# A change to a kernel

A Trainium2 kernel in raw Bass. Each change is traced through the code before it is run; then its result is given, and at the end why.

## The inputs

From the reference program:

~~~python
D_MODEL = 1024
BATCH = 1
SEQ = 512
DEPTH = 1
N_BRANCH = 4
D_MIX = D_MODEL // N_BRANCH
HEAD_A = 64
H_A = D_MIX // HEAD_A
LORA_W = 32
LORA_A = 32
LORA_V = 32
LORA_G = 64
LNX_EPS = 64e-5
CHUNK = 128
GROUP_B = 64
G_B = D_MIX // GROUP_B
CONV_K = 3
GROUP_D = 16
G_D = D_MIX // GROUP_D
N_STATE = 64
D_FF = 4 * D_MODEL
EPS = 1e-6
LN_EPS = 1e-5
A_COLS = 3 * D_MIX + LORA_W + LORA_A + LORA_G
B_COLS = 2 * D_MIX
C_COLS = 3 * D_MIX
D_COLS = D_MIX
GATE_COLS = N_BRANCH * D_MODEL
OFF_B = A_COLS
OFF_C = OFF_B + B_COLS
OFF_D = OFF_C + C_COLS
OFF_G = OFF_D + D_COLS
N_IN = OFF_G + GATE_COLS
DEPTH_2 = 2
HEAD_DIM = 64
N_HEADS_TOTAL = D_MODEL // HEAD_DIM
N_MEM_HEADS = 4
N_MIX_HEADS = N_HEADS_TOTAL - N_MEM_HEADS
D_MIX_2 = N_MIX_HEADS * HEAD_DIM
D_MEMQ = N_MEM_HEADS * HEAD_DIM
MEM_TOKENS = 256
D_FF_2 = 2816
CONV_WIDTH = 3
ROPE_THETA = 10000.0
Q_BLOCK = 128
DILATED_BRANCHES = ((128, 1), (512, 4), (2048, 16))
N_MIXERS = 2
N_A_LAYERS = (DEPTH_2 + 1) // 2
def setup_inputs(seed=0):
    out = dict(first_inputs(seed))
    for name, value in second_inputs(seed + 1).items():
        if name != "x":
            out[name + "_2"] = value
    return out
def setup_inputs(seed=0):
    import zlib
    import numpy as np
    out = dict(_drawn_inputs(seed))
    spreads = {}
    factors = {'rwkv_w2': 8.0,
     'rwkv_a0': 8.0,
     'rwkv_kk': 2.952,
     'rwkv_ka': 2.771,
     'rwkv_lnx_w': 5.404,
     'rwkv_lnx_b': 8.0,
     'sg_ln_w': 5.601,
     'sg_ln_b': 8.0,
     'sg_bs': 3.898,
     's5_a_re': 64.0,
     's5_a_im': 64.0,
     's5_b_re': 64.0,
     's5_b_im': 64.0,
     's5_c_re': 64.0,
     's5_c_im': 64.0,
     's5_log_dt': 64.0,
     'norm_mem_2': 4.68,
     'conv_b_2': 2.759}
    for name, (base, spread) in spreads.items():
        noise = np.random.default_rng([zlib.crc32(name.encode()), seed]).standard_normal(out[name].shape)
        drawn = base * np.exp(spread * noise) if base else spread * noise
        out[name] = __import__('jax').numpy.asarray(drawn.astype(out[name].dtype))
    for name, factor in factors.items():
        out[name] = (out[name] * factor).astype(out[name].dtype)
    return out
~~~

## The kernel

This version passes the check below. Parts that the changes do not touch are left out, as marked.

~~~python
from contextlib import ExitStack
import numpy as np
import concourse.bass as bass
from concourse import mybir
from concourse.alu_op_type import AluOpType as ALU
F32 = mybir.dt.float32
F32R = mybir.dt.float32r
ACT = mybir.ActivationFunctionType
AX = mybir.AxisListType
P = 128
T = 512
D = 1024
KT = D // P
DM = 256
H_A, HD = 4, 64
C = 32
NCK = T // C
NB = 4
FF_GROUPS = 4096 // D
FF2 = 2816 // P
FF2_GROUPS = [8, 8, 6]
NH, NMH = 12, 4
MT = 256
QB = T // P
S5T = 8
Q = 8
NQ = T // Q
SLOTS, BANKS, ADA = 4, 4, 4
N_FOX, N_DIL = 21, 20
N_KV = 4
EPS, LN_EPS, LNX_EPS = 1e-6, 1e-5, 64e-5
NEG = -1e30
PI = float(np.pi)
PI_IN = 3.1415925
TWO_PI = [6.28125, 0.0019350051879882812, 3.019916e-07]
ROUND = 1.5 * 2.0 ** 23
def mixer_pieces():
    order = [("conv_in", 6), ("sg_in", 4), ("s5_in", 2), ("rwkv_in", 7)]
    order += [("conv_gate", 4), ("conv_out", 1)] * 2
    order += [("sg_gate", 4), ("sg_out", 1), ("sg_gate", 4), ("s5_gate", 4), ("sg_out", 1)]
    order += [("s5_gate", 1), ("s5_out", 1)] * 4
    return order + [("rwkv_gate", 8), ("rwkv_out", 2)]
def vec_columns():
    sizes = [("c", 8), ("ada_b", 48), ("g_mix", 8), ("mu", 7), ("w0", 2), ("a0", 2), ("kk", 2), ("ka", 2), ("rk", 2),
             ("sg_w", 2), ("sg_b", 2), ("conv_w", 6), ("s5_d", 2), ("a_re", 8), ("a_im", 8), ("log_dt", 8),
             ("g_ffn", 8), ("g_final1", 8), ("g_mix2", 16), ("g_mem2", 16), ("g_ffn2", 16), ("b_f", 1),
             ("cw2", 2 * 3 * 44), ("cb2", 2 * 44), ("g_final", 8), ("lnx_w", 64), ("lnx_b", 64)]
    at, cols = 0, {}
    for name, n in sizes:
        cols[name] = (at, n)
        at += n
    return cols, at
VEC, NVEC = vec_columns()
def const_columns():
    sizes = [("ident", 128), ("ones", 128), ("hsum", 128), ("lt", 64), ("gt", 64), ("ge", 64),
             ("stack", 64), ("sum32", 32), ("hm", 2), ("rot", 128)]
    at, cols = 0, {}
    for name, n in sizes:
        cols[name] = (at, n)
        at += n
    return cols, at
CON, NCON = const_columns()
X_DONE = [8 + 8 * FF_GROUPS + 8, 8 + 8 * FF_GROUPS + 8 + 8 + 24]
NP, NMP = NH // 2, NMH // 2
UNITS = [(pair, b, (b + 1) * P, b * (b + 1) // 2 * P) for pair in range(NP) for b in range(QB)] + \
        [(NP + pair, b, MT, 0) for pair in range(NMP) for b in range(QB)]
P_SETS = 3
class Counts:
    def __init__(self):
        self.value = {}
    def next(self, name, by=1):
        self.value[name] = self.value.get(name, 0) + by
        return self.value[name]
def build(nc, A, out):
# ... lines 75 to 80 left out
    with ExitStack() as ctx:
        def sb(name, shape, dt=F32):
            return ctx.enter_context(nc.sbuf_tensor(name, shape, dt))
        sems = {}
        def S(name):
            if name not in sems:
                sems[name] = ctx.enter_context(nc.semaphore(name))
            return sems[name]
# ... lines 89 to 100 left out
        ARENA = 21504
# ... lines 102 to 106 left out
        banks8 = ctx.enter_context(nc.psum_tensor("ps", [P, 8, T], F32))
        ps = [banks8[:, i, :] for i in range(8)]
        PA, PB, PC, PD = ps[4:]
        a_dram = nc.dram_tensor("pair_scores", (H_A, C, NCK, C), F32, kind="Internal").ap()
        t_dram = nc.dram_tensor("pair_inverse", (2, H_A, NCK, C // 2, C), F32, kind="Internal").ap()
        kern_dram = nc.dram_tensor("s5_kernels", (2 * Q - 1, 16, 256), F32, kind="Internal").ap()
        u_dram = nc.dram_tensor("s5_u", (8, 16, 2, Q, NQ), F32, kind="Internal").ap()
        y_dram = nc.dram_tensor("s5_y", (Q, 16, 2, 8, NQ), F32, kind="Internal").ap()
        def V(name, i=0, n=None):
            at, size = VEC[name]
            return vec[:, at + i:at + i + (n or 1)]
        def K(name):
            at, size = CON[name]
            return con[:, at:at + size]
# ... lines 121 to 141 left out
        rw_in = place([("r", (2, T)), ("k", (2, T)), ("v", (2, T)), ("m", (T,)), ("lw", (2, T)), ("a", (2, T)),
                       ("kk", (2, T)), ("cum", (2, T)), ("e", (2, T))], at=base_at)
        rw_bd = place([("ab", (NCK, 64)), ("akT", (NCK, 64)), ("vt", (NCK, 64)), ("rbT", (NCK, 64)),
                       ("rkT", (NCK, 64)), ("tT", (NCK, 64)), ("kt", (NCK, P))], at=base_at)
        rw_sol = place([("as", (C, C)), ("z", (C // 2, C)), ("o", (NCK, 64))],
                       at=max(rw_in["end"], rw_bd["end"]))
# ... lines 148 to 152 left out
        sg_m = place([("z", (4, T)), ("mu", (T,)), ("sq", (2, T)), ("ws", (4, P)), ("bs", (2, P)), ("caus", (P,))],
                     at=base_at + 7 * T)
        sg_m["vt"] = sg_m["sq"].rearrange("p k (n c) -> p k n c", n=QB)
        assert sg_m["end"] <= sol_at
        s5_m = place([("e", (2, S5T, P)), ("toep", (16, Q, 16)), ("g", (2, S5T, P)), ("u_turned", (16, NQ)),
# ... lines 158 to 169 left out
        def gate_room(p):
            if p < 12:
                return work[:, 2 + p % 4, :] if p % 4 < 2 else sol_o[:, T * (p % 4 - 2):T * (p % 4 - 1)]
            if p < 16:
                return late_rooms[p - 12]
            if p < 20 or 24 <= p < 28:
                return arena[:, 2048 + p % 4 * T:2048 + p % 4 * T + T]
            if p < 24:
                return arena[:, sol_at + p % 4 * T:sol_at + p % 4 * T + T] if p < 23 else late_rooms[0]
            return arena[:, 4096 + p % 4 * T:4096 + p % 4 * T + T]
# ... lines 180 to 195 left out
        rw_bt = rw_pad["k"].rearrange("p a n h c -> p (a n h c)").rearrange("p (n c) -> p n c", n=NCK)
        state = work[:, 2, 0:6 * HD].rearrange("p (a b c) -> p a b c", a=3, b=2)
        chain_y = work[:, 3, 0:2 * HD].rearrange("p (a b) -> p a b", a=2)
        block = ctx.enter_context(nc.Block())
        lora = work[:, 5, 0:DM]
        masks = work[:, 0:3, :].rearrange("p a b -> p (a b)")[:, 0:(QB * (QB + 1) // 2) * P]
        def mn(pair, k):
            return pair[:, k // 2, MT * (k % 2):MT * (k % 2) + MT]
# ... lines 204 to 295 left out
            def load_high(q):
                if q >= SLOTS:
                    pool.wait_ge(S("w_used"), q - SLOTS + 1)
                pool.dma_start(w_hi[:, q % SLOTS, :], A["w"][q]).then_inc(S(f"high_in{q % SLOTS}"), 16)
            def load_low(q):
                pool.wait_ge(S(f"high_in{q % SLOTS}"), 16 * (q // SLOTS + 1))
                pool.tensor_scalar(w_lo[:, q % SLOTS, :], w_hi[:, q % SLOTS, :].bitcast(F32), -1.0, 0.0,
                                   ALU.mult, ALU.add).then_inc(S("negated"), 1)
                pool.wait_ge(S("negated"), q + 1)
                pool.dma_start(w_lo[:, q % SLOTS, :], A["w"][q], accum_op=ALU.add).then_inc(S(f"low_in{q % SLOTS}"), 16)
# ... lines 306 to 316 left out
        def _(dve):
            n = Counts()
            def do(ins, name="dve_step"):
                ins.then_inc(S(name), 1)
                dve.wait_ge(S(name), n.next(name))
            def need(name, by=1):
                dve.wait_ge(S(name), n.next(name, by))
            def both_parts(hi, lo, src, name):
                do(dve.tensor_copy(hi, src))
                do(dve.tensor_tensor(lo, src, hi.bitcast(F32), ALU.subtract), name)
            def add_square(k, sq, acc):
                need("square")
                if k == 0:
                    do(dve.tensor_copy(acc, sq(k)), "square_used")
                else:
                    do(dve.tensor_tensor(acc, acc, sq(k), ALU.add), "square_used")
            def add_square_x(k):
                add_square(k, lambda k: work[:, k % 2, :], work[:, 2, :])
            def last_terms(update, gain=None, after=add_square_x):
                def finish(k):
                    after(k)
                    if gain is not None:
                        need("h_high")
                        do(dve.scalar_tensor_tensor(h_lo[:, k, :], x[:, k, :], gain(k), h_hi[:, k, :].bitcast(F32),
                                                    ALU.mult, ALU.subtract), "h_ready")
                for k in range(KT):
                    update(k)
                    if k:
                        finish(k - 1)
                finish(KT - 1)
            def two_squares(k):
                for slot, acc in ((0, work[:, 2, :]), (1, work[:, 3, :])):
                    add_square(k, lambda _: work[:, slot, :], acc)
            def finish_rstd():
                need("rms_ready")
                do(dve.reciprocal(rstd, rstd))
            def norm_start():
                need("rms_ready")
                do(dve.reciprocal(work[:, 3, :], work[:, 3, :]))
            def norm(gain, shift):
                def low(k):
                    need("h_high")
                    do(dve.scalar_tensor_tensor(h_lo[:, k, :], work[:, 4 + k % 2, :], shift(k), h_hi[:, k, :].bitcast(F32),
                                                ALU.add, ALU.subtract), "h_ready")
                for k in range(KT):
                    do(dve.scalar_tensor_tensor(work[:, 4 + k % 2, :], x[:, k, :], gain(k), work[:, 3, :], ALU.mult, ALU.mult), "norm_scaled")
                    if k:
                        low(k - 1)
                low(KT - 1)
            def add_to_x(k, gate=None):
                need("tile")
                bank = ps[n.value["bank"] % BANKS]
                if gate is None:
                    do(dve.tensor_tensor(x[:, k, :], bank[:], x[:, k, :], ALU.add), "dve_freed")
                else:
                    do(dve.scalar_tensor_tensor(x[:, k, :], bank[:], gate, x[:, k, :], ALU.mult, ALU.add), "dve_freed")
                n.value["bank"] += 1
            n.value["bank"] = 0
            def tile():
                need("tile")
                n.value["bank"] += 1
                return ps[(n.value["bank"] - 1) % BANKS]
            def skip(tiles):
                n.next("tile", tiles)
                n.value["bank"] += tiles
            def modulate(group, a, b):
                for k in range(a, b):
                    q, acc = 8 * group + k, ada_m["sum"][:, group % 2, :]
                    dve.wait_ge(S(f"ada_in{q % ADA}"), 16 * (q // ADA + 1))
                    w = ada_m["ada"][:, q % ADA, :]
                    if k == 0:
                        do(dve.tensor_scalar(acc, w, c_act[:, k:k + 1], None, ALU.mult), "ada_used")
                    else:
                        do(dve.scalar_tensor_tensor(acc, w, c_act[:, k:k + 1], acc, ALU.mult, ALU.add), "ada_used")
                if b == 8:
                    do(dve.memset(small[:, 39, :], 0.0), "ada_sum")
            def modulation(group, groups=1):
                if group < 3:
                    dve.wait_ge(S("ada_taken"), 8 * (group + groups))
                else:
                    need("ada_total", groups)
                cols = slice(8 * group, 8 * (group + groups))
                do(dve.tensor_tensor(mod[:, cols], PA[:, cols], V("ada_b", 8 * group, 8 * groups), ALU.add))
            def shifted(i):
                v = rw_in
                dst = [v["r"][:, 0], v["r"][:, 1], v["k"][:, 0], v["k"][:, 1], v["v"][:, 0], v["v"][:, 1], v["m"]][i]
                bank = tile()
                do(dve.tensor_scalar(dst, bank[:], keep[:, i:i + 1], None, ALU.mult))
                do(dve.scalar_tensor_tensor(dst[:, 1:], bank[:, :T - 1], V("mu", i), dst[:, 1:], ALU.mult, ALU.add), "dve_freed")
            def vector_recurrence():
                v, bd, sol = rw_in, rw_bd, rw_sol
                e, cum, lw, kk = v["e"], v["cum"], v["lw"], v["kk"]
                reset = e[:, 1, :]
# ... lines 410 to 446 left out
                half = lambda ap, g: ap[64 * g:64 * g + 64].rearrange("p (n t) -> p n t", t=C)
                pad = lambda name, k, g: rw_pad[name][64 * g:64 * g + 64, k, :, g, :]
                pc = small[:, 25:29, :].rearrange("p a b -> p (a b)").rearrange("p (k n) -> p k n", k=2)
                for k in range(2):
                    need("rw_exp")
                    for g in range(2):
                        do(dve.tensor_tensor(pad("r", k, g), half(v["r"][:, k], g), half(e[:, 0], g), ALU.mult))
                    do(dve.tensor_copy(pc[:, k, :], e[:, 0].rearrange("p (n t) -> p n t", t=C)[:, :, C - 1]))
                    do(dve.tensor_tensor(lw[:, k], cum[:, k], lw[:, k], ALU.subtract), "rw_before")
                    need("rw_exp")
                    for g in range(2):
                        do(dve.scalar_tensor_tensor(pad("a", k, g), half(kk[:, k], g), -1.0, half(e[:, 1], g), ALU.mult, ALU.mult))
                    need("rw_exp")
                    for g in range(2):
                        do(dve.tensor_tensor(pad("b", k, g), half(v["a"][:, k], g), half(e[:, 0], g), ALU.mult))
                        do(dve.tensor_tensor(pad("k", k, g), half(v["k"][:, k], g), half(e[:, 0], g), ALU.mult), "rw_padded")
                def bd_copy(dst, mask=None, per=8, name=None):
                    for q in range(NCK // per):
                        need("bd")
                        i = n.value["bd"] - 1
                        src = ps[4 + i % 4][:, 0:per * (T // per)].rearrange("p (n c) -> p n c", n=per)
                        d = dst[:, per * q:per * q + per, :]
                        if mask is None:
                            ins = dve.tensor_copy(d, src)
                        else:
                            ins = dve.tensor_tensor(d, src, mask.unsqueeze(1).broadcast_to((P, per, 64)), ALU.mult)
                        do(ins, "bd_used")
                bd_copy(bd["ab"], K("lt"))
                do(dve.memset(small[:, 39, :], 0.0), "ab_scores")
                bd_copy(bd["akT"], K("gt"))
                bd_copy(bd["rkT"], K("ge"))
                bd_copy(bd["rbT"], K("ge"))
                do(dve.memset(bd["tT"], 0.0), "tT_clear")
                bd_copy(bd["kt"], per=4)
                for k in range(2):
                    for g in range(2):
                        do(dve.tensor_copy(pad("k", k, g), half(v["v"][:, k], g)), "v_padded")
                bd_copy(bd["vt"])
                bd_copy(rw_bt, per=4)
                skip(4)
# ... lines 487 to 495 left out
                def beside():
                    skip(8)
                    for f in range(4):
                        yield from gate_steps(4 + f)
                    for f in range(KT):
                        if f % 2 == 0:
                            skip(1)
                        yield from gate_steps(f, glu_tiles=True)
                steps, turn = beside(), [0]
                def step_beside():
                    u = turn[0]
                    turn[0] += 1
                    if u not in (0, 10, 16, 18, 24, 26, 32, 34):
                        next(steps, None)
                do(dve.memset(state, 0.0), "state_set")
                for c in range(NCK):
                    now, then = c % 2, 1 - c % 2
                    for p in range(2):
                        do(dve.tensor_scalar(state[:, 2, p, :], state[:, now, p, :], pc[:, p, c:c + 1], None, ALU.mult))
                    need("rec_y", 2)
                    do(dve.tensor_copy(chain_y[0:64, 0, :], ps[4][0:64, 0:HD]), "rec_y_copied")
                    step_beside()
                    need("rec_sa", 2)
                    do(dve.tensor_copy(chain_y[0:64, 1, :], ps[6][0:64, 0:HD]), "rec_sa_copied")
                    step_beside()
                    for p in range(2):
                        need("rec_state")
                        if p == 0 and c:
                            need("rec_o")
                        do(dve.scalar_tensor_tensor(state[:, then, p, :], ps[4 + p][:, P:P + HD], pc[:, p, c:c + 1], state[:, 2, p, :],
                                                    ALU.mult, ALU.add), "state_set")
                    step_beside()
                for _ in steps:
                    pass
                need("rec_o")
                need("rec_o_copied", 2 * NCK)
                o, sq = sol["o"], bd["ab"]
                mean, var = small[:, 29:31, :].rearrange("p a b -> p (a b)"), small[:, 31:33, :].rearrange("p a b -> p (a b)")
                spread = lambda s: s.unsqueeze(2).broadcast_to((P, NCK, HD))
# ... lines 535 to 556 left out
            def vector_layer(layer):
# ... lines 558 to 573 left out
                def memory_norm(i):
                    if i < KT:
                        add_square(i, mem_sq, mem_total)
                    elif i == 9:
                        need("rms_ready")
                        do(dve.reciprocal(mem_rstd, mem_rstd))
                    elif i > 9:
                        for k in range(4 * (i - 10), 4 * (i - 10) + 4):
                            do(dve.scalar_tensor_tensor(mem_t(k), mem_in[:, k, :], V("g_mem2", 8 * layer + k), mem_rstd,
                                                        ALU.mult, ALU.mult))
                            both_parts(mn(g_hi, k), mn(g_lo, k), mem_t(k), "mem_ready")
# ... lines 585 to 600 left out
                def take(i):
                    need("v_turned")
                    do(dve.tensor_copy(at_m["v"][:, :, P * i:P * i + P], ps[6 + i % 2][:].rearrange("p (a b) -> p a b", a=QB)), "v_taken")
# ... lines 604 to 637 left out
                def pair_low(pair):
                    need("head_hi")
                    do(dve.tensor_tensor(g_lo[:, pair, :], ps[6 + pair % 2][:], g_hi[:, pair, :].bitcast(F32), ALU.subtract), "heads")
                for s in range(len(UNITS) + 1):
                    if s < len(UNITS):
# ... lines 643 to 645 left out
                        if pair < NP and layer == 1:
# ... lines 647 to 650 left out
                            src = pr
                        do(dve.tensor_reduce(top, src, AX.X, ALU.max, negate=True), "score_top")
                    if s:
                        u = s - 1
# ... lines 655 to 725 left out
            def turn_square(re, im):
                do(dve.tensor_tensor(t1, re, re, ALU.mult))
                do(dve.tensor_tensor(t2, im, im, ALU.mult))
                do(dve.tensor_tensor(t3, re, im, ALU.mult))
                do(dve.tensor_tensor(re, t1, t2, ALU.subtract))
                do(dve.tensor_scalar(im, t3, 2.0, None, ALU.mult))
            def complex_product(dst, a, b, tmp):
                do(dve.tensor_tensor(dst[0], a[0], b[0], ALU.mult))
                do(dve.tensor_tensor(tmp, a[1], b[1], ALU.mult))
                do(dve.tensor_tensor(dst[0], dst[0], tmp, ALU.subtract))
                do(dve.tensor_tensor(dst[1], a[0], b[1], ALU.mult))
                do(dve.tensor_tensor(tmp, a[1], b[0], ALU.mult))
                do(dve.tensor_tensor(dst[1], dst[1], tmp, ALU.add))
# ... lines 739 to 801 left out
            L = 1
# ... lines 803 to 835 left out
            count = [0]
            def gate_steps(f, glu_tiles=False):
                first = count[0] < 8
                bank = tile()
# ... lines 840 to 851 left out
            def gated(f):
                for _ in gate_steps(f):
                    pass
# ... lines 855 to 874 left out
            def s5_sums():
                need("s5_y_in", 32 * Q)
                for k in range(2):
                    do(dve.scalar_tensor_tensor(m["sum"][:, k, :], m["u"][:, k].rearrange("p j n -> p (j n)"), V("s5_d", k), m["y"][:, k, :],
                                                ALU.mult, ALU.add), "s5_sum")
            def s5_split():
                for k in range(2):
                    need("s5_gelu")
                    in_order = lambda v: v[:, 4 + k, :].rearrange("p (n j) -> p j n", j=Q)
                    both_parts(in_order(g_hi), in_order(g_lo), m["gelu"][:, k, :].rearrange("p (j n) -> p j n", j=Q), "s5_y")
# ... lines 885 to 890 left out
            def mixer_update(k):
                do(dve.scalar_tensor_tensor(x[:, k, :], tile()[:], mod[:, 16 + k:17 + k], x[:, k, :], ALU.mult, ALU.add), "x_done")
                modulate(3 + k // 4, 2 * (k % 4), 2 * (k % 4) + 2)
# ... lines 894 to 927 left out
        def _(act):
            n = Counts()
            n.value["bank"] = 0
            def do(ins, name="act_step"):
                ins.then_inc(S(name), 1)
                act.wait_ge(S(name), n.next(name))
            def need(name, by=1):
                act.wait_ge(S(name), n.next(name, by))
            def tile():
                need("tile")
                n.value["bank"] += 1
                return ps[(n.value["bank"] - 1) % BANKS]
            def skip(tiles):
                n.next("tile", tiles)
                n.value["bank"] += tiles
            def rms(tiles, src, sq, bank, dst, width, ready=None):
                for k in range(tiles):
                    if ready is not None:
                        act.wait_ge(S("x_done"), ready + k + 1)
                    done = n.value.get("square", 0)
                    if done >= 2:
                        act.wait_ge(S("square_used"), done - 1)
                    do(act.activation(sq(k), src(k), ACT.Square), "square")
                need("squares_total")
                do(act.activation(dst, bank[:, 0:width], ACT.Sqrt, bias=small[:, 38, 0:1], scale=1.0 / D), "rms_ready")
            def high_shifted(shift):
                for k in range(KT):
                    need("norm_scaled")
                    do(act.activation(h_hi[:, k, :], work[:, 4 + k % 2, :], ACT.Identity, bias=shift(k)), "h_high")
            def rms_x(ready=None):
                rms(KT, lambda k: x[:, k, :], lambda k: work[:, k % 2, :], PB, work[:, 3, :], T, ready)
            def square(src, dst, gain=1.0):
                done = n.value.get("square", 0)
                if done >= 2:
                    act.wait_ge(S("square_used"), done - 1)
                do(act.activation(dst, src, ACT.Square, scale=gain), "square")
            def root(bank, dst, width=T):
                need("squares_total")
                do(act.activation(dst, bank[:, 0:width], ACT.Sqrt, bias=small[:, 38, 0:1], scale=1.0 / D), "rms_ready")
            def high_and_squares(ready, gain, first=None):
                for k in range(KT):
                    act.wait_ge(S("x_done"), ready + k + 1)
                    if first is None:
                        square(x[:, k, :], work[:, k % 2, :])
                    else:
                        square(x[:, k, :], work[:, 0, :])
                        square(x[:, k, :], work[:, 1, :], first(k))
                    do(act.activation(h_hi[:, k, :], x[:, k, :], ACT.Identity, scale=gain(k)), "h_high")
                root(PB, rstd)
            def values(i, width, layer):
                bank = tile()
                act.wait_ge(S("v_turned"), 8 * layer + i - 1)
                do(act.activation(rope_t[:, i % 2, 0:width], bank[:, 0:width], ACT.Copy), "v_copied")
# ... lines 981 to 1013 left out
            for k in range(2):
                need("sg_turned")
                do(act.activation(m["vt"][:, k].rearrange("p n c -> p (n c)"), ps[6 + k][:], ACT.Copy), "sg_vt")
            m = s5_m
            need("s5_outputs", 2)
# ... lines 1019 to 1022 left out
            def gate():
# ... lines 1024 to 1026 left out
                elif 12 <= p < 16:
                    act.wait_ge(S("bd"), 18)
                    act.wait_ge(S("gated"), 12)
                elif 16 <= p < 20:
                    act.wait_ge(S("bd"), 18)
                elif 20 <= p < 23:
                    act.wait_ge(S("scratch_out"), 80 + 16 * H_A)
# ... lines 1034 to 1039 left out
            def glu_gate():
                skip(1)
                bank = tile()
                if count[1]:
                    act.wait_ge(S("glu_used"), count[1])
                do(act.activation(glu, bank[:], ACT.Sigmoid), "glu_gate")
                count[1] += 1
            def clear(i):
                do(act.activation(rw_pad["all"][:, 2048 * i:2048 * i + 2048], K("ident")[:, 0:1].broadcast_to((P, 2048)), ACT.Copy, scale=0.0),
                   "rw_cleared")
# ... lines 1050 to 1093 left out
            def outputs(c):
                need("rec_o")
                for p in range(2):
                    rows = slice(64 * p, 64 * p + 64)
                    at = P + HD
                    do(act.activation(rw_sol["o"][rows, c, :], ps[6 + p][rows, at:at + HD], ACT.Copy), "rec_o_copied")
            def beside():
                skip(4)
                for f in range(4):
                    gate()
                    yield
                    for _ in range(2):
                        glu_gate()
                        yield
                for f in range(4):
                    gate()
                    yield
            steps, turn = beside(), [0]
            def step_beside():
                turn[0] += 1
                if turn[0] - 1 in (8, 10, 12, 16, 18, 20, 24, 26, 28, 32, 34, 36, 40, 44):
                    next(steps)
            for c in range(NCK):
                need("rec_y", 2)
                do(act.activation(chain_y[64:128, 0, :], ps[5][64:128, 0:HD], ACT.Copy), "rec_y_copied1")
                step_beside()
                need("rec_sa", 2)
                do(act.activation(chain_y[64:128, 1, :], ps[7][64:128, 0:HD], ACT.Copy), "rec_sa_copied1")
                step_beside()
                outputs(c)
# ... lines 1124 to 1178 left out
                def pair_high(pair):
                    need("head_out")
                    do(act.activation(g_hi[:, pair, :], ps[6 + pair % 2][:], ACT.Copy), "head_hi")
# ... lines 1182 to 1223 left out
        def _(pe):
# ... lines 1225 to 1228 left out
            def need(name, by=1):
                pe.wait_ge(S(name), n.next(name, by))
            def open_piece():
                slot = piece[0] % SLOTS
                pe.wait_ge(S(f"low_in{slot}"), 16 * (piece[0] // SLOTS + 1))
                piece[0] += 1
                return slot
            def product_steps(slot, blocks, hi, lo, owner, width=T, first_block=0, ready=None, first=True):
                if len(freed) >= BANKS:
                    pe.wait_ge(S(freed[-BANKS][0]), freed[-BANKS][1])
# ... lines 1239 to 1253 left out
            def product(*args, **options):
                for _ in product_steps(*args, **options):
                    pass
            of = lambda pair: (lambda k: pair[:, k, :])
            h = (of(h_hi), of(h_lo))
            def project(tiles, owner, operand=h, width=T, blocks=8, ready=None):
                for i in range(tiles):
                    slot = open_piece()
                    product(slot, blocks, *operand, owner if isinstance(owner, str) else owner[i], width,
                            ready=ready if i == 0 else None)
            def h_tile(k):
                need("h_ready")
            def modulation(group):
                pe.wait_ge(S("ada_sum"), group - 2)
                for k in range(8):
                    mm = pe.matmul(PA[:, 8 * group + k:8 * group + k + 1], ada_m["sum"][:, group % 2, P * k:P * k + P], K("ones")[:, 0:1],
                                   start=True, stop=True)
                mm.then_inc(S("ada_total"), 1)
            def modulation_piece(q, slots):
                pe.wait_ge(S(f"ada_in{q % ADA}"), 16 * (q // ADA + 1))
                for k in range(8):
                    col = q // 8 * 8 + k
                    mm = pe.matmul(PA[:, col:col + 1], slots[:, q % ADA, P * k:P * k + P], small[:, 0, q % 8:q % 8 + 1],
                                   start=(q % 8 == 0 and k == 0), stop=(q % 8 == 7 and k == 7), skip_group_check=True)
                mm.then_inc(S("ada_taken"), 1)
            def total_squares(acc, width=T, count=KT, bank=PB):
                squares[0] += count
                pe.wait_ge(S("square_used"), squares[0])
                pe.matmul(bank[:, 0:width], K("ones"), acc, start=True, stop=True).then_inc(S("squares_total"), 1)
            def swap(i):
                pe.wait_ge(S("rope_copied"), i + 1)
                if i >= 2:
                    pe.wait_ge(S("rope_done"), i - 1)
                pe.matmul(ps[6 + i % 2][:], K("rot"), rope_t[:, i % 2, :], start=True, stop=True).then_inc(S("rope_swapped"), 1)
            def turn_values(i, width, layer):
                if i < 6:
                    pe.wait_ge(S("v_scaled"), 6 * layer + i + 1)
                else:
                    pe.wait_ge(S("v_copied"), 2 * layer + i - 5)
                if i >= 2:
                    pe.wait_ge(S("v_taken"), 8 * layer + i - 1)
                elif layer:
                    pe.wait_ge(S("rope_done"), 12)
                for b in range(width // P):
                    mm = pe.transpose(ps[6 + i % 2][:, P * b:P * b + P], rope_t[:, i % 2, P * b:P * b + P], K("ident"))
                mm.then_inc(S("v_turned"), 1)
            def attention(layer):
# ... lines 1301 to 1305 left out
                def scores(u):
# ... lines 1307 to 1312 left out
                    for g in range(2):
                        keys = at_m["k"][half(g), pair, 0:width] if pair < NP else at_m["km"][half(g), pair - NP, :]
                        mm = pe.matmul(bank(g)[:, 0:width], at_m["q"][half(g), pair, P * qb:P * qb + P], keys,
                                       start=True, stop=not fox)
                    if fox:
                        for g in range(2):
                            pe.matmul(bank(g)[:, 0:width], parts_r[half(g), :], h_lo[half(g), pair, 0:width], start=False, stop=False)
                        for g in range(2):
                            mm = pe.matmul(bank(g)[:, P * qb:P * qb + P], eye_r[:], causal_r[:], start=False, stop=True)
                    mm.then_inc(S("scores"), 1)
                def pair_output(pair):
# ... lines 1324 to 1385 left out
            project(1, "dve_freed")
            for k in range(2):
                need("sg_normed")
                for b in range(QB):
                    mm = pe.transpose(ps[6 + k][:, P * b:P * b + P], m["z"][:, 2 + k, P * b:P * b + P], K("ident"))
                mm.then_inc(S("sg_turned"), 1)
            project(1, "dve_freed")
            need("sg_w_masked")
            for k in range(2):
                need("sg_vt")
                for g in range(2):
                    for b in range(QB):
                        mm = pe.matmul(ps[4 + k][64 * g:64 * g + 64, P * b:P * b + P], m["vt"][:, k, b, 64 * g:64 * g + 64],
                                       m["ws"][:, 2 * k + g, :], start=True, stop=True)
                mm.then_inc(S("sg_mixed"), 1)
            project(1, "dve_freed")
            m = s5_m
            pe.wait_ge(S("s5_u_in"), 32 * Q)
            pe.wait_ge(S("sg_y"), 2)
            for s in range(S5T):
                for part in range(2):
                    for g in range(2):
                        mm = pe.matmul(ps[4 + part][halves[g], NQ * s:NQ * s + NQ], m["e"][:, part, s, halves[g]], m["u_turned"][:, 2 * s + g, :],
                                       start=True, stop=True)
            mm.then_inc(S("s5_inputs"), 2)
            project(2, "dve_freed")
            pe.wait_ge(S("s5_toep"), 1)
            need("s5_states")
            for s in range(S5T):
                for g in range(2):
                    cols = slice(NQ * s, NQ * s + NQ)
                    pe.matmul(ps[6 + g][:, cols], m["toep"][:, 2 * s + g].rearrange("p j c -> p (j c)"), m["u_turned"][:, 2 * s + g, :],
                              start=True, stop=False)
                    for part in range(2):
                        mm = pe.matmul(ps[6 + g][:, NQ * s + 1:NQ * s + NQ], m["g"][halves[g], part, s, :],
                                       m["w"][halves[g], part, NQ * s:NQ * s + NQ - 1], start=False, stop=(part == 1))
            mm.then_inc(S("s5_outputs"), 2)
            project(2, "dve_freed")
            def branch_out(b, tiles):
                y = (lambda k: g_hi[:, 2 * b + k, :], lambda k: g_lo[:, 2 * b + k, :])
                for q in range(tiles // 4):
                    slot = open_piece()
                    for i in range(4):
                        product(slot, 2, *y, "gated", first_block=2 * i, first=(i == 0))
            v, bd = rw_in, rw_bd
            project(2, "gate")
            pe.wait_ge(S("lora_in"), 16)
            pe.wait_ge(S("rw_m"), 2)
            pe.wait_ge(S("s5_out"), 2)
            def adapted(rows, first_bank, after=None):
                for k in range(2):
                    if after is not None:
                        pe.wait_ge(S(after), k + 1)
                    pe.matmul(ps[first_bank + k][:], lora[rows, P * k:P * k + P], v["m"][rows, :],
                              start=True, stop=True).then_inc(S("rw_adapted"), 1)
            adapted(slice(0, 32), 4)
            adapted(slice(32, 64), 6)
            project(2, "gate")
            adapted(slice(64, 128), 4, "rw_decay")
            pe.wait_ge(S("conv_y"), 2)
            branch_out(0, 4)
            for k in range(2):
                need("rw_kk_square")
                pe.wait_ge(S("rw_g"), k + 1)
                pe.matmul(ps[4 + k][:], K("hsum"), v["e"][:, k], start=True, stop=True).then_inc(S("rw_head_sum"), 1)
            project(4, "gate")
            for k in range(2):
                need("rw_rk")
                pe.wait_ge(S("rw_a"), k + 1)
                pe.matmul(ps[6 + k][:], K("hsum"), v["e"][:, k], start=True, stop=True).then_inc(S("rw_head_sum"), 1)
            branch_out(0, 4)
            pe.wait_ge(S("rw_padded"), 4)
            banks = [0]
            def blocks(lhs, rhs, width, per):
                for q in range(NCK // per):
                    i = banks[0]
                    if i >= 4:
                        pe.wait_ge(S("bd_used"), i - 3)
                    banks[0] += 1
                    for c in range(per):
                        for p in range(2):
                            mm = pe.matmul(ps[4 + i % 4][64 * p:64 * p + 64, width * c:width * c + width], lhs(p, per * q + c),
                                           rhs(p, per * q + c), start=True, stop=True)
                    mm.then_inc(S("bd"), 1)
            pad = lambda name: (lambda p, c: rw_pad[name][:, p, c].rearrange("a h t -> a (h t)"))
            blocks(pad("a"), pad("b"), 64, 8)
            project(1, "gate")
            blocks(pad("k"), pad("a"), 64, 8)
            project(1, "gate")
            blocks(pad("k"), pad("r"), 64, 8)
            project(1, "gate")
            blocks(pad("b"), pad("r"), 64, 8)
            project(1, "gate")
            blocks(pad("k"), lambda p, c: K("ident"), P, 4)
            pe.wait_ge(S("v_padded"), 4)
            blocks(pad("k"), lambda p, c: K("stack"), 64, 8)
            blocks(pad("b"), lambda p, c: K("ident"), P, 4)
            branch_out(1, 4)
            project(4, "gate")
            project(4, "gate")
            def beside():
                y = lambda b: (lambda k: g_hi[:, 2 * b + k, :], lambda k: g_lo[:, 2 * b + k, :])
                slot = open_piece()
                for i in range(4):
                    yield from product_steps(slot, 2, *y(1), "gated", first_block=2 * i, first=(i == 0))
                for _ in range(4):
                    yield from product_steps(open_piece(), 8, *h, "gate")
                    slot = open_piece()
                    for i in range(4):
                        yield from product_steps(slot, 2, *y(2), "glu_gate" if i % 2 else "gated", first_block=2 * i, first=(i == 0))
                for _ in range(4):
                    yield from product_steps(open_piece(), 8, *h, "gate")
            steps = beside()
            pe.wait_ge(S("tT_in"), 16 * 8)
            pe.wait_ge(S("bd_used"), 18)
            pe.wait_ge(S("s5_y"), 2)
            rows = halves
            at_s, at_o = slice(P, P + HD), slice(P + HD, P + 2 * HD)
            for c in range(NCK):
                now = c % 2
                for p in range(2):
                    need("state_set", 1 if c or p == 0 else 0)
                    pe.matmul(ps[4 + p][rows[p], 0:HD], bd["akT"][rows[p], c, :], bd["vt"][rows[p], c, :], start=True, stop=False)
                    pe.matmul(ps[4 + p][rows[p], 0:HD], pad("a")(p, c), state[:, now, p, :], start=False, stop=True).then_inc(S("rec_y"), 1)
                next(steps, None)
                if c:
                    need("rec_o_copied", 2)
                for p in range(2):
                    need("rec_y_copied1" if p else "rec_y_copied")
                    pe.matmul(ps[6 + p][rows[p], 0:HD], bd["tT"][rows[p], c, :], chain_y[rows[p], 0, :],
                              start=True, stop=True).then_inc(S("rec_sa"), 1)
                next(steps, None)
                for p in range(2):
                    pe.matmul(ps[4 + p][:, at_s], bd["kt"][rows[p], c, :], bd["vt"][rows[p], c, :], start=True, stop=False)
                    need("rec_sa_copied1" if p else "rec_sa_copied")
                    pe.matmul(ps[4 + p][:, at_s], rw_bt[rows[p], c, :], chain_y[rows[p], 1, :], start=False, stop=True).then_inc(S("rec_state"), 1)
                for p in range(2):
                    pe.matmul(ps[6 + p][rows[p], at_o], pad("r")(p, c), state[:, now, p, :], start=True, stop=False)
                    pe.matmul(ps[6 + p][rows[p], at_o], bd["rbT"][rows[p], c, :], chain_y[rows[p], 1, :], start=False, stop=False)
                    mm = pe.matmul(ps[6 + p][rows[p], at_o], bd["rkT"][rows[p], c, :], bd["vt"][rows[p], c, :], start=False, stop=True)
                mm.then_inc(S("rec_o"), 1)
                next(steps, None)
            for _ in steps:
                pass
            project(4, "gate")
            pe.wait_ge(S("o_padded"), 2)
            opad = rw_pad["a"].rearrange("p a n h c -> p (a n h c)").rearrange("p (n x) -> p n x", n=NCK)
            for p in range(2):
                rows = slice(64 * p, 64 * p + 64)
                for c in range(NCK):
                    mm = pe.matmul(ps[4 + p][:, C * c:C * c + C], opad[rows, c, :], K("sum32")[rows, :], start=True, stop=True)
                mm.then_inc(S("rw_o"), 1)
            pe.wait_ge(S("rw_out"), 2)
            branch_out(3, 8)
            for q in range(16, 24):
                modulation_piece(q, ada_m["ada"])
            project(7, "x_done", ready=lambda k: need("merged"))
            modulation(3)
            project(1, "x_done")
            modulation(4)
            g = (of(g_hi), of(g_lo))
            hidden = lambda k: need("hidden")
            total_squares(work[:, 2, :])
            for group in range(FF_GROUPS):
                project(8, "hidden_relu", ready=h_tile if group == 0 else None)
                project(2, "x_done", operand=g, ready=hidden)
                if group == 0:
                    modulation(5)
                project(6, "x_done", operand=g)
            n.next("x_done", 8)
            for layer in range(2):
                if layer == 0:
                    project(1, "dve_freed", ready=h_tile)
                    total_squares(work[:, 2, :], count=2 * KT)
                    total_squares(work[:, 3, :], count=0, bank=PA)
                    project(9, "dve_freed")
                    total_squares(mem_total, MT)
                    project(2, "dve_freed")
                else:
                    for i in range(12):
                        project(1, "rope_copied", ready=h_tile if i == 0 else None)
                        if i == 0:
                            total_squares(work[:, 2, :])
                        else:
                            swap(i - 1)
                        if i == 9:
                            total_squares(mem_total, MT)
                    swap(11)
                for i in range(6):
                    project(1, "v_scaled")
                    if i:
                        turn_values(i - 1, T, layer)
                turn_values(5, T, layer)
                project(3 if layer == 0 else 2, "dve_freed")
                mem = (lambda k: mn(g_hi, k), lambda k: mn(g_lo, k))
                project(2, "dve_freed", operand=mem, width=MT, ready=lambda k: need("mem_ready"))
                for i in range(2):
                    project(1, "v_copied", operand=mem, width=MT)
                    if i:
                        turn_values(6, MT, layer)
                turn_values(7, MT, layer)
                attention(layer)
                pe.wait_ge(S("heads"), (NP + NMP) * (layer + 1))
                project(8, "x_done", operand=g)
                for group, pairs in enumerate(FF2_GROUPS):
                    if group == 0:
                        project(1, "conv_scaled", ready=h_tile)
                        total_squares(work[:, 2, :])
                    project(2 * pairs - (group == 0), "conv_scaled")
                    project(8, "x_done", operand=g, blocks=pairs, ready=hidden)
            total_squares(work[:, 2, :])
def pieces_of(w):
    k = w.shape[0] // P
    out = np.zeros((w.shape[1] // P, P, D), w.dtype)
    out[:, :, :k * P] = w.reshape(k, P, -1, P).transpose(2, 1, 0, 3).reshape(-1, P, k * P)
    return out
def small_pieces_of(w):
    return w.reshape(2, P, -1, 4, P).transpose(2, 1, 3, 0, 4).reshape(-1, P, D)
def columns(v):
    return v.reshape(-1, P).T
def constants():
    i, j = np.arange(P)[:, None], np.arange(64)[None, :]
    same = (i // C % 2) == (j // C)
    rot = np.zeros((P, P))
    for k in range(P):
        if k % HD < HD // 2:
            rot[k, k + HD // 2] = 1
        else:
            rot[k, k - HD // 2] = -1
    con = {"ident": np.eye(P), "ones": np.ones((P, P)), "hsum": np.kron(np.eye(2), np.ones((HD, HD))),
           "lt": same & (j % C < i % C), "gt": same & (j % C > i % C), "ge": same & (j % C >= i % C),
           "stack": (i % HD) == j, "sum32": (i % C) == np.arange(C)[None, :], "hm": (i // C % 2) == np.arange(2)[None, :],
           "rot": rot}
    con = np.concatenate([con[name] for name in CON], axis=1).astype(np.float32)
    c = np.arange(C // 2)[None, :, None] + (C // 2) * (np.arange(P)[:, None, None] // 64)
    eye = (c == np.arange(C)[None, None, :]).reshape(P, -1).astype(np.float32)
    q, k = np.arange(T)[:, None], np.arange(T)[None, :]
    fox = np.where(k <= q, 0.0, NEG)
    d = q - k
    count = ((d >= 0) & (d <= P)).astype(int) + ((d >= 0) & (d % 4 == 0)) + ((d >= 0) & (d % 16 == 0))
    dil = np.where(count > 0, np.log(np.maximum(count, 1)), NEG)
    by_block = lambda m: np.concatenate([m[b * P:b * P + P, 0:(b + 1) * P] for b in range(QB)], axis=1).astype(np.float32)
    inv = (np.float32(1.0) / np.float32(10000.0) ** (np.arange(0, HD, 2, dtype=np.float32) / np.float32(HD))).astype(np.float32)
    ang = np.arange(T, dtype=np.float32)[:, None] * inv[None, :]
    rope = np.stack([np.tile(np.cos(ang).T, (4, 1)), np.tile(np.sin(ang).T, (4, 1))], axis=1).astype(np.float32)
    caus = (np.arange(P)[:, None] <= np.arange(P)[None, :]).astype(np.float32)
    part_rows = np.zeros((P, P), np.float32)
    for g in range(2):
        part_rows[64 * g:64 * g + 3] = 1
    return dict(con=con, eye=eye, part_rows=part_rows, mask_fox=np.ascontiguousarray(fox[:P, :P].astype(np.float32)), mask_dil=by_block(dil), rope=rope, caus=caus, s5_zeros=np.zeros(((Q - 1) * 16, 256), np.float32))
def layout(i):
    i = {k: np.asarray(v) for k, v in i.items()}
    first = {k: v[0] for k, v in i.items() if not k.endswith("_2") and v.ndim > 1 and v.shape[0] == 1}
    w_in = first["w_in"]
    a_cols = 3 * DM + 128
    off_c, off_d, off_g = a_cols + 2 * DM, a_cols + 5 * DM, a_cols + 6 * DM
    glu = first["s5_glu_w"].reshape(DM, 2, KT, P).transpose(0, 2, 1, 3).reshape(DM, 2 * D)
    gates = pieces_of(w_in[:, off_g:])
    sources = {"conv_in": pieces_of(w_in[:, off_c:off_d]), "sg_in": pieces_of(w_in[:, a_cols:off_c]),
               "s5_in": pieces_of(w_in[:, off_d:off_g]), "rwkv_in": pieces_of(w_in[:, :a_cols]),
# ... lines 1646 to 1691 left out
def kernel(**inputs):
    import concourse.bacc as bacc
    from concourse.bass_utils import run_bass_kernel_spmd
    nc = bacc.Bacc("TRN2", target_bir_lowering=False, num_devices=1, dynamic_dma_scratch_size=4096)
    arrays = layout(inputs)
    aps = {k: nc.dram_tensor(f"in_{k}", v.shape, mybir.dt.from_np(v.dtype), kind="ExternalInput").ap() for k, v in arrays.items()}
    out = nc.dram_tensor("out_y", (P, KT, T), F32, kind="ExternalOutput").ap()
    build(nc, aps, out)
    r = run_bass_kernel_spmd(nc, [{f"in_{k}": v for k, v in arrays.items()}], core_ids=[0])
    y = r.results[0]["out_y"]
    return np.ascontiguousarray(y.transpose(2, 1, 0)).reshape(1, T, D)
~~~

## The check

Each version is built for the chip and then run in the instruction-level simulator with its race detector on. The run must end, and the outputs must be finite and agree with the reference within bounds. A version can fail by a data race, a semaphore race, a deadlock, NaN or inf, wrong values, a read of memory that it has not written, or a refusal by the build. The simulator fills memory that was never written with NaN and refuses most reads of bytes that still belong to an earlier tile.

## Change 1, to the kernel above

~~~diff
--- before.py
+++ after.py
@@ -1504,8 +1504,9 @@
             for c in range(NCK):
                 now = c % 2
                 for p in range(2):
+                    pe.matmul(ps[4 + p][rows[p], 0:HD], bd["akT"][rows[p], c, :], bd["vt"][rows[p], c, :], start=True, stop=False)
+                for p in range(2):
                     need("state_set", 1 if c or p == 0 else 0)
-                    pe.matmul(ps[4 + p][rows[p], 0:HD], bd["akT"][rows[p], c, :], bd["vt"][rows[p], c, :], start=True, stop=False)
                     pe.matmul(ps[4 + p][rows[p], 0:HD], pad("a")(p, c), state[:, now, p, :], start=False, stop=True).then_inc(S("rec_y"), 1)
                 next(steps, None)
                 if c:
@@ -1517,12 +1518,15 @@
                 next(steps, None)
                 for p in range(2):
                     pe.matmul(ps[4 + p][:, at_s], bd["kt"][rows[p], c, :], bd["vt"][rows[p], c, :], start=True, stop=False)
+                for p in range(2):
                     need("rec_sa_copied1" if p else "rec_sa_copied")
                     pe.matmul(ps[4 + p][:, at_s], rw_bt[rows[p], c, :], chain_y[rows[p], 1, :], start=False, stop=True).then_inc(S("rec_state"), 1)
                 for p in range(2):
-                    pe.matmul(ps[6 + p][rows[p], at_o], pad("r")(p, c), state[:, now, p, :], start=True, stop=False)
-                    pe.matmul(ps[6 + p][rows[p], at_o], bd["rbT"][rows[p], c, :], chain_y[rows[p], 1, :], start=False, stop=False)
-                    mm = pe.matmul(ps[6 + p][rows[p], at_o], bd["rkT"][rows[p], c, :], bd["vt"][rows[p], c, :], start=False, stop=True)
+                    pe.matmul(ps[6 + p][rows[p], at_o], bd["rbT"][rows[p], c, :], chain_y[rows[p], 1, :], start=True, stop=False)
+                for p in range(2):
+                    pe.matmul(ps[6 + p][rows[p], at_o], bd["rkT"][rows[p], c, :], bd["vt"][rows[p], c, :], start=False, stop=False)
+                for p in range(2):
+                    mm = pe.matmul(ps[6 + p][rows[p], at_o], pad("r")(p, c), state[:, now, p, :], start=False, stop=True)
                 mm.then_inc(S("rec_o"), 1)
                 next(steps, None)
             for _ in steps:
~~~

### Trace

1. The hunks, all in the TensorE chunk loop.
- Hunk 1: the opening matmul `akT`·`vt` into `ps[4 + p][rows[p], 0:HD]` (`start=True`) moves into its own p loop, ahead of `need("state_set", ...)`. It touches banks 4 and 5, `state_set` and `rec_y`.
- Hunk 2a: the opening matmul `kt`·`vt` into `ps[4 + p][:, at_s]` gets its own p loop. For p=1 it now comes before `need("rec_sa_copied")`.
- Hunk 2b: the three output matmuls into `ps[6 + p][rows[p], at_o]` are split by p and reordered to `rbT` (start), `rkT`, `pad("r")` (stop). It touches banks 6 and 7 and `rec_o`.

2. No wait or increment is added or removed. `rec_y`, `rec_state` and `rec_o` rise by 2, 2 and 1 per chunk, on matmuls, as before. Only positions change.

3. The `state_set` values. VectorE makes it 1 with `do(dve.memset(state, 0.0), "state_set")`. Each chunk then adds one per p in `do(dve.scalar_tensor_tensor(state[:, then, p, :], ps[4 + p][:, P:P + HD], ...), "state_set")`. Chunk c's update gives 2c+2 for p=0 and 2c+3 for p=1. TensorE waits for 1, 1 at c=0; for 2, 3 at c=1; for 16, 17 at c=8; for 30, 31 at c=15. So the wait at chunk c, p is the completion of VectorE's read of bank 4+p, columns 128–191, all 128 partitions, for chunk c−1. In the old order this wait stood ahead of the opening write into that bank.

4. Hunk 1, c=0. The opening matmuls follow `pe.wait_ge(S("bd_used"), 18)`. `bd_copy` runs 2+2+2+2+4+2+4 = 18 copies, so all earlier reads of banks 4–7 are complete and `akT` and `vt` are written. This trip is ordered.

5. Hunk 1, c=1. Does anything still order the opening write into bank 4 (partitions 0–63, columns 0–63) after VectorE's chunk-0 read of `ps[4][:, 128:192]`? That read waits on `need("rec_state")` ≥ 1, plus `need("rec_o")` only when c>0. After the `rec_state` matmuls TensorE issues six output matmuls with no wait, then `next(steps, None)`, then the two opening matmuls. The last printed TensorE wait on VectorE before them is `need("rec_sa_copied")` of chunk 0. VectorE increments that before its `step_beside()` and before the state updates, so it does not cover the read.

6. `product_steps` is partly left out. Its printed wait is on `freed[-BANKS]`, an owner semaphore for a bank among 0–3 from four products earlier. No printed line ties it to `state_set`. If `beside()` were exhausted, `next(steps, None)` would issue nothing at all.

7. Is it a conflict when the columns differ (0–63 written, 128–191 read)? The Trainium skill, "PSUM — Partial Sum Buffer", states that two engines on one bank and 32-partition quadrant collide even at disjoint columns, and that the guard is by bank and quadrant. The write covers quadrants 0–1 of bank 4, and the read covers all four. Bank 5 is the same case: the write covers partitions 64–127 and the p=1 update reads all partitions. The same holds at c=8 (values 16, 17) and c=15 (values 30, 31), where the waits now come only after both opening writes. The pair is unordered, which is a PSUM bank conflict.

8. Hunk 2a. The p=1 opening write covers bank 5, all partitions. ScalarE's read `ps[5][64:128, 0:HD]` increments `rec_y_copied1`, which TensorE has already waited on in the `tT` loop. VectorE's previous read of bank 5 is covered by `state_set` 2c+1, waited earlier in the chunk. Both accesses are closed.

9. Hunk 2b. The first writes to banks 6 and 7 follow `need("rec_sa_copied")` and `need("rec_sa_copied1")`, so the `0:HD` reads are done and `chain_y[:, 1]` is written. `need("rec_o_copied", 2)` covers the previous outputs. `state[:, now]` is overwritten by VectorE in chunk c+1 only after `need("rec_o")`. That increment sits on the last matmul, and "TensorE: Matmul & The Clock Gate" in the Trainium skill states that matmuls complete in program order. Closed.

10. Accumulation bits. The interleaved p groups use different banks (4/5 and 6/7), so each `start=True` clears only its own bank, and no other start falls inside an open group. The reordered sum differs only by rounding. At p=1 the order puts `rkT` (operand rows 64–127) before `pad("r")` (128 rows) in bank 7, with a bank-6 matmul between. This is a change of tile shape within a bank, ranked below step 7.

11. Weighing. No wait can block forever that did not before, since every count is unchanged and TensorE's waits and increments keep their order among themselves. Operands are the same and legal, and the values are right whenever the timing is benign. The missing ordering of step 7 exists on every schedule from c=1 onward, between the TensorE write into bank 4 or 5 and the VectorE state update reading that bank. The forecast is a data race, met first at chunk 1.

Verdict before the run: it fails with a data race (chance of passing: 17 in 100).

### Result

The version failed with a data race.

~~~text
PsumBankConflict: PSUM bank conflict (core 0): DVE READ(ps) and the earlier PE WRITE(ps) both use PSUM bank 4, partitions 0-31, and nothing orders them: the earlier instruction is PE instruction #1562 and engine DVE is only synchronized with PE instructions through #1548.
Prior Instruction I-11004 :  PE Matmult out=[dt.float32@ps_set+2048:[[4096, 64], [1, 64]]] in=[dt.float32@arena_set+12352:[[21504, 64], [1, 64]], dt.float32@arena_set+11328:[[21504, 64], [1, 64]]] start_tensor_calc=True stop_tensor_calc=False tile_size=(64, 64) tile_position=(0, 0) 
Current Instruction I-3231 : DVE TensorScalarPtr wait:S[rec_state]>=1 out=[dt.float32@work_set+1152:[[3072, 128], [1, 64]]] in=[dt.float32@ps_set+2176:[[4096, 128], [1, 64]], dt.float32@small_set+200:[[320, 128], [1, 1]], dt.float32@work_set+1280:[[3072, 128], [1, 64]]] op0=AluOpType.mult reverse0=False op1=AluOpType.add reverse1=False apply_transpose=False is_tensor_scalar_addr=False is_scalar_tensor_tensor=True is_tensor_tensor_scan=False negate_second_output=False  update:S[state_set]++1
~~~

## Trying a fix

Steps 5 and 7 found this fault: PE #1562, the `start=True` opening into bank 4, against the DVE read at `rec_state` ≥ 1, ordered only through #1548. The repair must put each `state_set` wait ahead of its bank's opening write; bank 5 has the same slip.

~~~diff
--- before.py
+++ after.py
@@ -1505,7 +1505,7 @@
                 now = c % 2
                 for p in range(2):
+                    need("state_set", 1 if c or p == 0 else 0)
                     pe.matmul(ps[4 + p][rows[p], 0:HD], bd["akT"][rows[p], c, :], bd["vt"][rows[p], c, :], start=True, stop=False)
                 for p in range(2):
-                    need("state_set", 1 if c or p == 0 else 0)
                     pe.matmul(ps[4 + p][rows[p], 0:HD], pad("a")(p, c), state[:, now, p, :], start=False, stop=True).then_inc(S("rec_y"), 1)
                 next(steps, None)
~~~

The waits at chunk 1 become 2 before bank 4's opening and 3 before bank 5's, so both chunk-0 reads are complete. Counts stay the same, and both waits still precede every `state` operand. The first `rec_y` matmul now also waits for the p=1 update, which needs only earlier `rec_state` and `rec_o` increments, so no cycle forms. The split output groups use separate banks; their rounding and a hidden ordering fault are the remaining risks. Chance of passing: 91 in 100.

The patched version passed the check.

The run confirms that waiting for `state_set` before each opening write removes the bank conflict; the patched version was not run on a chip. The patch cures the fault, but gives up the hoist above `need("state_set", ...)`. The forecast's "needs only earlier `rec_state` and `rec_o` increments" is false: VectorE also passes `need("rec_y", 2)`, `need("rec_sa", 2)` and its `step_beside()` steps first. The lines of `gate_steps` behind those steps are partly left out, so that no cycle forms is shown by the run and not by the printed code alone. Hunks 2a and 2b passed together with this patch.

## Why change 1 failed

The rule is that two engines must not use one PSUM bank and quadrant unordered, even at disjoint columns; it comes from the Trainium skill, "PSUM — Partial Sum Buffer". Before the change, each `state_set` wait stood ahead of its opening write. By that page a chip is harmed too: if the accesses overlap in time, it raises `PSUM_COLLISION` and the read can return wrong data (not run).

The trace in hindsight. Steps 5 and 7 decided it and hold for the pair that the message names. Step 6 rested on the left-out `product_steps`; the message settles that it orders nothing for the first pair. The claims for bank 5 and later chunks in steps 7 and 11 rest on the same left-out lines, and no run tested them alone.

The order doubted in step 10, `rkT` before `pad("r")` in bank 7, also stands in the patched version. The simulator accepts it, which settles nothing about the chip.

To carry over. When a matmul is hoisted above a wait because its operands do not need that wait, check whether the wait also covered another engine's earlier access, a read or a write, to the output's PSUM bank and quadrant, at any columns, and whether anything else still orders the two. Here that access was a read from the previous loop trip.
